# Vector-engine order of weight-slab splitting and accumulator waits in the gated part of each pooling group

A Trainium2 kernel in raw Bass, reviewed for correctness before it was run.

## The reference

~~~python
import jax, jax.numpy as jnp
from jax import lax
import numpy as np
import math
D_MODEL = 2048
BATCH = 1
SEQ = 256
DEPTH = 2
CHUNK = 64
QBLOCK = 128
N_A_LAYERS = DEPTH // 2
N_B_LAYERS = DEPTH - N_A_LAYERS
EXPAND = 2
W_A = EXPAND * D_MODEL
POOL_WINDOWS = (2, 4, 8, 16)
N_POOL_GROUPS = len(POOL_WINDOWS)
G_A = W_A // N_POOL_GROUPS
N_HEADS = 16
QK_NOPE = 128
QK_ROPE = 64
QK_HEAD = QK_NOPE + QK_ROPE
V_HEAD = 128
KV_LORA = 512
Q_LORA = 512
W_B = N_HEADS * V_HEAD
ROPE_THETA = 10000.0
EPS = 1e-6
def rmsnorm(x, g):
    x32 = x.astype(jnp.float32)
    r = x32 * lax.rsqrt(jnp.mean(x32 * x32, axis=-1, keepdims=True) + EPS)
    return (r * g.astype(jnp.float32)).astype(x.dtype)
def rope_tables(positions):
    inv = ROPE_THETA ** (-jnp.arange(0, QK_ROPE, 2, dtype=jnp.float32) / QK_ROPE)
    ang = positions.astype(jnp.float32)[..., None] * inv
    return jnp.cos(ang), jnp.sin(ang)
def apply_rope(t, cos, sin):
    c = cos[:, :, None, :].astype(t.dtype)
    s = sin[:, :, None, :].astype(t.dtype)
    t1, t2 = t[..., : QK_ROPE // 2], t[..., QK_ROPE // 2:]
    return jnp.concatenate([t1 * c - t2 * s, t2 * c + t1 * s], axis=-1)
def qk_norm_rope(t, g, cos, sin):
    t = rmsnorm(t, g)
    return jnp.concatenate([t[..., :QK_NOPE], apply_rope(t[..., QK_NOPE:], cos, sin)], axis=-1)
def causal_mean_pool(u, w):
    B, S, C = u.shape
    u32 = u.astype(jnp.float32)
    c0 = jnp.concatenate([jnp.zeros((B, 1, C), jnp.float32), jnp.cumsum(u32, axis=1)], axis=1)
    padded = jnp.pad(c0, ((0, 0), (w - 1, 0), (0, 0)))
    window_sum = c0[:, 1:] - padded[:, :S]
    count = jnp.minimum(jnp.arange(1, S + 1, dtype=jnp.float32), float(w))
    return (window_sum / count[None, :, None]).astype(u.dtype)
def pool_mixer_layer(x, norm_g, w_in, w_group, scale, w_out):
    B, S, _ = x.shape
    h = rmsnorm(x, norm_g)
    proj = h @ w_in
    u, gate = proj[..., :W_A], proj[..., W_A:]
    u = u.reshape(B, S, N_POOL_GROUPS, G_A)
    pooled = jnp.stack(
        [causal_mean_pool(u[:, :, gi], w) - u[:, :, gi] for gi, w in enumerate(POOL_WINDOWS)],
        axis=2)
    y = jnp.einsum('bsgc,gcd->bsgd', pooled, w_group).reshape(B, S, W_A) * scale
    y = y * jax.nn.silu(gate)
    return x + y @ w_out
def shared_kv(x, kv_norm_g, kv_w_a, kv_latent_g, kv_w_b, k_norm_g, cos, sin):
    B, S, _ = x.shape
    h = rmsnorm(x, kv_norm_g)
    ckv = h @ kv_w_a
    c, k_rope = ckv[..., :KV_LORA], ckv[..., KV_LORA:]
    c = rmsnorm(c, kv_latent_g)
    kv = (c @ kv_w_b).reshape(B, S, N_HEADS, QK_NOPE + V_HEAD)
    k_nope, v = kv[..., :QK_NOPE], kv[..., QK_NOPE:]
    k_rope = jnp.broadcast_to(k_rope[:, :, None, :], (B, S, N_HEADS, QK_ROPE))
    k = qk_norm_rope(jnp.concatenate([k_nope, k_rope], axis=-1), k_norm_g, cos, sin)
    return k, v
def chunk_causal_attention(q, k, v):
    S = q.shape[1]
    scale = QK_HEAD ** -0.5
    outs = []
    for i in range(S // QBLOCK):
        q0, k_end = i * QBLOCK, (i + 1) * QBLOCK
        s = jnp.einsum('bqhd,bkhd->bhqk', q[:, q0:k_end], k[:, :k_end],
                       preferred_element_type=jnp.float32) * scale
        q_chunk = (q0 + jnp.arange(QBLOCK)) // CHUNK
        k_chunk = jnp.arange(k_end) // CHUNK
        mask = k_chunk[None, :] <= q_chunk[:, None]
        s = jnp.where(mask[None, None], s, -1e30)
        p = jax.nn.softmax(s, axis=-1).astype(v.dtype)
        outs.append(jnp.einsum('bhqk,bkhd->bqhd', p, v[:, :k_end]))
    return jnp.concatenate(outs, axis=1)
def mla_layer(x, k, v, norm_g, w_in, q_latent_g, w_q_b, q_norm_g, w_out, cos, sin):
    B, S, _ = x.shape
    h = rmsnorm(x, norm_g)
    proj = h @ w_in
    q_lat, gate = proj[..., :Q_LORA], proj[..., Q_LORA:]
    q = (rmsnorm(q_lat, q_latent_g) @ w_q_b).reshape(B, S, N_HEADS, QK_HEAD)
    q = qk_norm_rope(q, q_norm_g, cos, sin)
    o = chunk_causal_attention(q, k, v).reshape(B, S, W_B)
    return x + (o * jax.nn.silu(gate)) @ w_out
def first_inputs(seed: int = 0) -> dict:
    key = jax.random.key(seed)
    ks = jax.random.split(key, 24)
    f32 = jnp.float32
    def w(k, shape, fan_in):
        return jax.random.normal(k, shape, f32) * (fan_in ** -0.5)
    def gain(k, shape):
        return 1.0 + 0.02 * jax.random.normal(k, shape, f32)
    x = jax.random.normal(ks[0], (BATCH, SEQ, D_MODEL), f32)
    offsets = jax.random.randint(ks[1], (BATCH,), 0, 64, dtype=jnp.int32) * CHUNK
    positions = (offsets[:, None] + jnp.arange(SEQ, dtype=jnp.int32)[None, :]).astype(jnp.int32)
    return {
        "x": x,
        "positions": positions,
        "a_norm_g": gain(ks[2], (N_A_LAYERS, D_MODEL)),
        "a_w_in": w(ks[3], (N_A_LAYERS, D_MODEL, 2 * W_A), D_MODEL),
        "a_w_group": w(ks[4], (N_A_LAYERS, N_POOL_GROUPS, G_A, G_A), G_A),
        "a_scale": gain(ks[5], (N_A_LAYERS, W_A)),
        "a_w_out": w(ks[6], (N_A_LAYERS, W_A, D_MODEL), W_A),
        "kv_norm_g": gain(ks[7], (D_MODEL,)),
        "kv_w_a": w(ks[8], (D_MODEL, KV_LORA + QK_ROPE), D_MODEL),
        "kv_latent_g": gain(ks[9], (KV_LORA,)),
        "kv_w_b": w(ks[10], (KV_LORA, N_HEADS * (QK_NOPE + V_HEAD)), KV_LORA),
        "k_norm_g": gain(ks[11], (QK_HEAD,)),
        "b_norm_g": gain(ks[12], (N_B_LAYERS, D_MODEL)),
        "b_w_in": w(ks[13], (N_B_LAYERS, D_MODEL, Q_LORA + W_B), D_MODEL),
        "b_q_latent_g": gain(ks[14], (N_B_LAYERS, Q_LORA)),
        "b_w_q_b": w(ks[15], (N_B_LAYERS, Q_LORA, N_HEADS * QK_HEAD), Q_LORA),
        "b_q_norm_g": gain(ks[16], (N_B_LAYERS, QK_HEAD)),
        "b_w_out": w(ks[17], (N_B_LAYERS, W_B, D_MODEL), W_B),
    }
def first_block(x, positions, a_norm_g, a_w_in, a_w_group, a_scale, a_w_out,
              kv_norm_g, kv_w_a, kv_latent_g, kv_w_b, k_norm_g,
              b_norm_g, b_w_in, b_q_latent_g, b_w_q_b, b_q_norm_g, b_w_out):
    cos, sin = rope_tables(positions)
    k = v = None
    for layer in range(DEPTH):
        if layer < N_A_LAYERS:
            x = pool_mixer_layer(x, a_norm_g[layer], a_w_in[layer], a_w_group[layer],
                                 a_scale[layer], a_w_out[layer])
        else:
            if layer == N_A_LAYERS:
                k, v = shared_kv(x, kv_norm_g, kv_w_a, kv_latent_g, kv_w_b, k_norm_g, cos, sin)
            j = layer - N_A_LAYERS
            x = mla_layer(x, k, v, b_norm_g[j], b_w_in[j], b_q_latent_g[j], b_w_q_b[j],
                          b_q_norm_g[j], b_w_out[j], cos, sin)
    return x
DEPTH_2 = 1
HEAD_DIM = 64
A_HEADS = 16
A_KV_HEADS = 2
WINDOW = 128
BLOCK = 128
B_HEADS = 16
KV_RANK = 256
IDX_HEADS = 16
IDX_DIM = 64
TOPK_MAX = 256
NUM_BUCKETS = 32
MAX_DISTANCE = 128
D_FF = 5632
CONV_WIDTH = 3
NEG_INF = -1e30
IDX_SCALE = IDX_DIM ** -0.5 * IDX_HEADS ** -0.5
MIX_WIDTH = (A_HEADS + B_HEADS) * HEAD_DIM
A_Q = A_HEADS * HEAD_DIM
A_KV = A_KV_HEADS * HEAD_DIM
B_Q = B_HEADS * HEAD_DIM
I_Q = IDX_HEADS * IDX_DIM
IN_WIDTH = A_Q + 2 * A_KV + B_Q + KV_RANK + I_Q + IDX_DIM + IDX_HEADS
SPLIT_POINTS = (
    A_Q,
    A_Q + A_KV,
    A_Q + 2 * A_KV,
    A_Q + 2 * A_KV + B_Q,
    A_Q + 2 * A_KV + B_Q + KV_RANK,
    A_Q + 2 * A_KV + B_Q + KV_RANK + I_Q,
    A_Q + 2 * A_KV + B_Q + KV_RANK + I_Q + IDX_DIM,
)
def rms_norm(x, g):
    xf = x.astype(jnp.float32)
    y = xf * lax.rsqrt(jnp.mean(xf * xf, axis=-1, keepdims=True) + EPS)
    return (y * g.astype(jnp.float32)).astype(x.dtype)
def rel_bucket(dist):
    n = jnp.maximum(dist, 0)
    max_exact = NUM_BUCKETS // 2
    nf = jnp.maximum(n, 1).astype(jnp.float32)
    large = max_exact + (jnp.log(nf / max_exact) / math.log(MAX_DISTANCE / max_exact)
                         * (NUM_BUCKETS - max_exact)).astype(jnp.int32)
    large = jnp.minimum(large, NUM_BUCKETS - 1)
    return jnp.where(n < max_exact, n, large)
def swa_attention(q, k, v, sinks, rel_table):
    Bsz, T, H, D = q.shape
    nblk = T // BLOCK
    G = H // A_KV_HEADS
    qb = q.reshape(Bsz, nblk, BLOCK, A_KV_HEADS, G, D)
    pad = ((0, 0), (BLOCK, 0), (0, 0), (0, 0))
    kp = jnp.pad(k, pad).reshape(Bsz, nblk + 1, BLOCK, A_KV_HEADS, D)
    vp = jnp.pad(v, pad).reshape(Bsz, nblk + 1, BLOCK, A_KV_HEADS, D)
    kb = jnp.concatenate([kp[:, :-1], kp[:, 1:]], axis=2)
    vb = jnp.concatenate([vp[:, :-1], vp[:, 1:]], axis=2)
    s = jnp.einsum('bnqkgd,bnskd->bnkgqs', qb, kb).astype(jnp.float32) * (D ** -0.5)
    i = jnp.arange(BLOCK, dtype=jnp.int32)[:, None]
    j = jnp.arange(2 * BLOCK, dtype=jnp.int32)[None, :]
    dist = i + BLOCK - j
    in_window = (dist >= 0) & (dist < WINDOW)
    key_pos = jnp.arange(nblk, dtype=jnp.int32)[:, None, None] * BLOCK - BLOCK + j[None]
    valid = in_window[None] & (key_pos >= 0)
    bias = jnp.transpose(rel_table[rel_bucket(dist)], (2, 0, 1))
    bias = bias.reshape(A_KV_HEADS, G, BLOCK, 2 * BLOCK).astype(jnp.float32)
    s = jnp.where(valid[None, :, None, None], s + bias[None, None], NEG_INF)
    sink = sinks.astype(jnp.float32).reshape(A_KV_HEADS, G)[None, None, :, :, None, None]
    m = jnp.maximum(jnp.max(s, axis=-1, keepdims=True), sink)
    e = jnp.exp(s - m)
    p = e / (jnp.sum(e, axis=-1, keepdims=True) + jnp.exp(sink - m))
    o = jnp.einsum('bnkgqs,bnskd->bnqkgd', p.astype(v.dtype), vb)
    return o.reshape(Bsz, T, H * D)
def dsa_attention(q, c_kv, w_uk, w_uv, q_idx, k_idx, w_idx, rel_table):
    Bsz, T, H, D = q.shape
    nblk = T // BLOCK
    topk = min(TOPK_MAX, T // 4)
    scale = D ** -0.5
    key_pos = jnp.arange(T, dtype=jnp.int32)
    def one_block(blk):
        start = blk * BLOCK
        qpos = start + jnp.arange(BLOCK, dtype=jnp.int32)
        qi = lax.dynamic_slice_in_dim(q_idx, start, BLOCK, axis=1)
        wi = lax.dynamic_slice_in_dim(w_idx, start, BLOCK, axis=1)
        qb = lax.dynamic_slice_in_dim(q, start, BLOCK, axis=1)
        dots = jnp.einsum('bqhd,bsd->bqhs', qi, k_idx).astype(jnp.float32)
        index_score = jnp.einsum('bqh,bqhs->bqs', wi.astype(jnp.float32),
                                 jax.nn.relu(dots)) * IDX_SCALE
        causal = key_pos[None, :] <= qpos[:, None]
        index_score = jnp.where(causal[None], index_score, NEG_INF)
        _, sel = lax.top_k(index_score, topk)
        c_sel = jax.vmap(lambda ck, ix: ck[ix])(c_kv, sel)
        q_lat = jnp.einsum('bqhd,hrd->bqhr', qb, w_uk)
        s = jnp.einsum('bqhr,bqkr->bqhk', q_lat, c_sel).astype(jnp.float32) * scale
        dist = qpos[None, :, None] - sel
        bias = jnp.moveaxis(rel_table[rel_bucket(dist)], -1, 2).astype(jnp.float32)
        s = jnp.where((dist >= 0)[:, :, None, :], s + bias, NEG_INF)
        p = jax.nn.softmax(s, axis=-1).astype(c_sel.dtype)
        o_lat = jnp.einsum('bqhk,bqkr->bqhr', p, c_sel)
        o = jnp.einsum('bqhr,hrd->bqhd', o_lat, w_uv)
        return o.reshape(Bsz, BLOCK, H * D)
    out = lax.map(one_block, jnp.arange(nblk, dtype=jnp.int32))
    return jnp.transpose(out, (1, 0, 2, 3)).reshape(Bsz, T, H * D)
def conv_ffn(h, w_up, conv_w, conv_b, w_down):
    u, g = jnp.split(h @ w_up, 2, axis=-1)
    u = lax.conv_general_dilated(
        u, conv_w[:, None, :], window_strides=(1,), padding=((CONV_WIDTH - 1, 0),),
        dimension_numbers=('NWC', 'WIO', 'NWC'), feature_group_count=D_FF) + conv_b
    return (jax.nn.silu(u) * g) @ w_down
def second_inputs(seed: int = 0) -> dict:
    key = jax.random.key(seed)
    ks = jax.random.split(key, 20)
    f32 = jnp.float32
    nrm = lambda k, shape, s: jax.random.normal(k, shape, f32) * s
    return {
        "x": nrm(ks[0], (BATCH, SEQ, D_MODEL), 1.0),
        "c": nrm(ks[1], (BATCH, D_MODEL), 1.0),
        "w_mod": nrm(ks[2], (DEPTH_2, D_MODEL, 6 * D_MODEL), D_MODEL ** -0.5),
        "b_mod": nrm(ks[3], (DEPTH_2, 6 * D_MODEL), 0.02),
        "norm_attn": 1.0 + nrm(ks[4], (DEPTH_2, D_MODEL), 0.02),
        "w_in": nrm(ks[5], (DEPTH_2, D_MODEL, IN_WIDTH), D_MODEL ** -0.5),
        "attn_sinks": nrm(ks[6], (DEPTH_2, A_HEADS), 0.5),
        "kv_norm": 1.0 + nrm(ks[7], (DEPTH_2, KV_RANK), 0.02),
        "w_uk": nrm(ks[8], (DEPTH_2, B_HEADS, KV_RANK, HEAD_DIM), KV_RANK ** -0.5),
        "w_uv": nrm(ks[9], (DEPTH_2, B_HEADS, KV_RANK, HEAD_DIM), KV_RANK ** -0.5),
        "rel_bias": nrm(ks[10], (NUM_BUCKETS, A_HEADS + B_HEADS), 0.3),
        "w_out": nrm(ks[11], (DEPTH_2, MIX_WIDTH, D_MODEL), MIX_WIDTH ** -0.5),
        "norm_ffn": 1.0 + nrm(ks[12], (DEPTH_2, D_MODEL), 0.02),
        "w_up": nrm(ks[13], (DEPTH_2, D_MODEL, 2 * D_FF), D_MODEL ** -0.5),
        "conv_w": nrm(ks[14], (DEPTH_2, CONV_WIDTH, D_FF), CONV_WIDTH ** -0.5),
        "conv_b": nrm(ks[15], (DEPTH_2, D_FF), 0.02),
        "w_down": nrm(ks[16], (DEPTH_2, D_FF, D_MODEL), D_FF ** -0.5),
        "norm_final": 1.0 + nrm(ks[17], (D_MODEL,), 0.02),
    }
def second_block(x, c, w_mod, b_mod, norm_attn, w_in, attn_sinks, kv_norm, w_uk, w_uv,
              rel_bias, w_out, norm_ffn, w_up, conv_w, conv_b, w_down, norm_final):
    Bsz, T, _ = x.shape
    rel_a = rel_bias[:, :A_HEADS]
    rel_b = rel_bias[:, A_HEADS:]
    c_act = jax.nn.silu(c)
    for l in range(DEPTH_2):
        mod = c_act @ w_mod[l] + b_mod[l]
        sh1, sc1, g1, sh2, sc2, g2 = [m[:, None, :] for m in jnp.split(mod, 6, axis=-1)]
        h = rms_norm(x, norm_attn[l]) * (1.0 + sc1) + sh1
        qa, ka, va, qb, ckv, qi, ki, wi = jnp.split(h @ w_in[l], SPLIT_POINTS, axis=-1)
        qa = qa.reshape(Bsz, T, A_HEADS, HEAD_DIM)
        ka = ka.reshape(Bsz, T, A_KV_HEADS, HEAD_DIM)
        va = va.reshape(Bsz, T, A_KV_HEADS, HEAD_DIM)
        qb = qb.reshape(Bsz, T, B_HEADS, HEAD_DIM)
        ckv = rms_norm(ckv, kv_norm[l])
        qi = qi.reshape(Bsz, T, IDX_HEADS, IDX_DIM)
        out_a = swa_attention(qa, ka, va, attn_sinks[l], rel_a)
        out_b = dsa_attention(qb, ckv, w_uk[l], w_uv[l], qi, ki, wi, rel_b)
        mix = jnp.concatenate([out_a, out_b], axis=-1) @ w_out[l]
        x = x + g1 * mix
        h = rms_norm(x, norm_ffn[l]) * (1.0 + sc2) + sh2
        x = x + g2 * conv_ffn(h, w_up[l], conv_w[l], conv_b[l], w_down[l])
    return rms_norm(x, norm_final)
def setup_inputs(seed=0):
    out = dict(first_inputs(seed))
    for name, value in second_inputs(seed + 1).items():
        if name != "x":
            out[name + "_2"] = value
    return out
def reference(
    x, positions, a_norm_g, a_w_in, a_w_group, a_scale, a_w_out, kv_norm_g, kv_w_a, kv_latent_g,
    kv_w_b, k_norm_g, b_norm_g, b_w_in, b_q_latent_g, b_w_q_b, b_q_norm_g, b_w_out, c_2,
    w_mod_2, b_mod_2, norm_attn_2, w_in_2, attn_sinks_2, kv_norm_2, w_uk_2, w_uv_2, rel_bias_2,
    w_out_2, norm_ffn_2, w_up_2, conv_w_2, conv_b_2, w_down_2, norm_final_2,
):
    x = first_block(
        x, positions, a_norm_g, a_w_in, a_w_group, a_scale, a_w_out, kv_norm_g, kv_w_a,
        kv_latent_g, kv_w_b, k_norm_g, b_norm_g, b_w_in, b_q_latent_g, b_w_q_b, b_q_norm_g,
        b_w_out,
    )
    return second_block(
        x, c_2, w_mod_2, b_mod_2, norm_attn_2, w_in_2, attn_sinks_2, kv_norm_2, w_uk_2, w_uv_2,
        rel_bias_2, w_out_2, norm_ffn_2, w_up_2, conv_w_2, conv_b_2, w_down_2, norm_final_2,
    )
_drawn_inputs = setup_inputs
def setup_inputs(seed=0):
    import zlib
    import numpy as np
    out = dict(_drawn_inputs(seed))
    spreads = {}
    factors = {'a_norm_g': 3.294,
     'a_scale': 4.562,
     'kv_norm_g': 8.0,
     'kv_latent_g': 8.0,
     'k_norm_g': 8.0,
     'b_norm_g': 8.0,
     'b_q_latent_g': 8.0,
     'b_q_norm_g': 8.0,
     'norm_attn_2': 17.196,
     'attn_sinks_2': 64.0,
     'kv_norm_2': 64.0,
     'norm_ffn_2': 33.792,
     'conv_b_2': 62.104,
     'norm_final_2': 7.812,
     'b_mod_2': 3.54,
     'rel_bias_2': 8.0}
    for name, (base, spread) in spreads.items():
        noise = np.random.default_rng([zlib.crc32(name.encode()), seed]).standard_normal(out[name].shape)
        drawn = base * np.exp(spread * noise) if base else spread * noise
        out[name] = __import__('jax').numpy.asarray(drawn.astype(out[name].dtype))
    for name, factor in factors.items():
        out[name] = (out[name] * factor).astype(out[name].dtype)
    return out
~~~

## The kernel before

This version deadlocked:

~~~text
DeadlockException: Deadlock detected!
simulate(): machine quiescent with 40 timeline(s) still parked — deadlock:
  core 0 I-1623: parked on SemWait { wait: SyncWait { sync_type: semaphore, id: 209, ant_name: Some("mod_used"), wait_mode: sem_ge_imm, wait_value: Some(11), wait_reg: None }, receive_overhead_ns: 8 }
  core 0 I-2203: parked on SemWait { wait: SyncWait { sync_type: semaphore, id: 100, ant_name: Some("raw_landed0"), wait_mode: sem_ge_imm, wait_value: Some(128), wait_reg: None }, receive_overhead_ns: 4 }
  core 0 I-253: parked on SemWait { wait: SyncWait { sync_type: semaphore, id: 105, ant_name: Some("lo_ready"), wait_mode: sem_ge_imm, wait_value: Some(29), wait_reg: None }, receive_overhead_ns: 0 }
  core 0 I-5106: parked on SemWait { wait: SyncWait { sync_type: semaphore, id: 108, ant_name: Some("acc_taken1"), wait_mode: sem_ge_imm, wait_value: Some(3), wait_reg: None }, receive_overhead_ns: 11 }
  core 0 I-9342: parked on DeviceAcquire { device: Engine { engine: PE, component: WAIT_STAGE }, role: OTHER, parts: DeviceParts { mask: 65535, mode: 0 } }
  core 0 I-9342: parked on SemWait { wait: SyncWait { sync_type: semaphore, id: 105, ant_name: Some("lo_ready"), wait_mode: sem_ge_imm, wait_value: Some(29), wait_reg: None }, receive_overhead_ns: 29 }
  core 0 I-9343: parked on DeviceAcquire { device: Engine { engine: PE, component: WAIT_STAGE }, role: OTHER, parts: DeviceParts { mask: 65535, mode: 0 } }
[cut]
~~~

Parts that the change does not touch are left out, as marked.

~~~python
from contextlib import ExitStack
import numpy as np
import concourse.bass as bass
from concourse import mybir
F32 = mybir.dt.float32
F32R = mybir.dt.float32r
I32 = mybir.dt.int32
ALU = mybir.AluOpType
ACT = mybir.ActivationFunctionType
AX = mybir.AxisListType
P = 128
TOK = 256
HALVES = TOK // P
D = 2048
KD = D // P
EPS = 1e-6
NEG = -1e30
POOL_WINDOWS = (2, 4, 8, 16)
GROUPS = len(POOL_WINDOWS)
W_A = 2 * D
G_A = W_A // GROUPS
PAD = max(POOL_WINDOWS)
HEADS = 16
NOPE, ROPE, VD, LORA = 128, 64, 128, 512
QK = NOPE + ROPE
CHUNK = 64
PAIRS = HEADS // 2
HD = 64
TILES = HEADS * HD // P
RANK = 256
TOPK = 64
WINDOW = 128
BUCKETS = 32
DFF = 5632
KF = DFF // P
FBLOCKS = DFF // 512
IDX_SCALE = HD ** -0.5 * HEADS ** -0.5
COL_QA, COL_KA, COL_VA, COL_QB, COL_C, COL_QI, COL_KW = 0, 1024, 1152, 1280, 2304, 2560, 3584
KW = HD + HEADS
T_KA, T_VA, T_QB, T_C, T_QI = COL_KA // P, COL_VA // P, COL_QB // P, COL_C // P, COL_QI // P
PROJ = COL_KW // P
N_VEC = 29
RING = 4
AHEAD = 3
SLAB_K = 2
SLAB_N = 512
SLAB = SLAB_K * SLAB_N
SC = P + TOK
V_A_NORM, V_A_SCALE, V_KV_NORM, V_KV_LAT, V_B_NORM, V_Q_LAT = 0, 16, 48, 64, 68, 84
V_NORM_ATTN, V_C, V_KV_NORM2, V_KN, V_QN, V_KR, V_QR, V_KRS, V_QRS = 88, 104, 120, 122, 123, 124, 125, 126, 127
V_BMOD, V_NORM_FFN, V_NORM_FIN, V_CONV, V_CONVB = 128, 224, 240, 256, 256 + 3 * KF
V_ROWS = V_CONVB + KF
TWO_PI_A = 6.28125
TWO_PI_B = float(np.float32(np.round((2 * np.pi - TWO_PI_A) * 2 ** 21) / 2 ** 21))
TWO_PI_C = float(2 * np.pi - TWO_PI_A - TWO_PI_B)
ROUND = 1.5 * 2 ** 23
PI_CLAMP = 3.1415925
def constants():
# ... lines 59 to 70 left out
    parts["rcount"] = np.tile(np.concatenate([1 / np.minimum(t + 1, w) for w in POOL_WINDOWS])[None], (P, 1))
    parts["rwindow"] = np.tile(np.array([1 / w for w in POOL_WINDOWS])[None], (P, 1))
    parts["inv_freq"] = np.tile(np.float32(10000.0) ** (-np.arange(0, ROPE, 2, dtype=np.float32) / np.float32(ROPE)), 4)[:, None]
# ... lines 74 to 81 left out
    parts["onehot"] = onehot
    cols, at = {}, 0
    for name, a in parts.items():
        cols[name] = (at, at + a.shape[1])
        at += a.shape[1]
    return np.ascontiguousarray(np.concatenate([a.astype(np.float32) for a in parts.values()], 1)), cols
SB_END = 229344
LOW, MOD_AT, W_AT, MID, H_AT, FAR = 16512, 73824, 82048, 114816, 148288, 181056
MOD_RING = 3
MOD_RAW_AT = SB_END - MOD_RING * 4096
GROUP_AT = [0] + [40 + 56 * g for g in range(GROUPS)]
MOD_TILES = 2 * KD
MOD_FROM = (4, 70, 130, 190, 255, 319)
MOD_END = (64, 124, 184, 249, 313, 377)
# ... lines 96 to 110 left out
def two_block_kernel(nc, t, out, cols):
    fixed = ExitStack()
    with fixed:
        def home(start, end):
            at = [start]
            def sb(name, shape, dt=F32):
                tile = nc.alloc_sbuf_tensor_at(name, shape, dt, offset=at[0])
                at[0] += -(-4 * int(np.prod(shape[1:])) // 32) * 32
                assert at[0] <= end, (name, at[0], end)
                return tile
            return sb
        def sem(name):
            return fixed.enter_context(nc.semaphore(name))
# ... lines 124 to 153 left out
        acc = [fixed.enter_context(nc.psum_tensor(f"acc{s}", [P, 4, TOK], F32)) for s in range(2)]
        sums = fixed.enter_context(nc.psum_tensor("sums", [P, 2, 512], F32))
        side = fixed.enter_context(nc.psum_tensor("side", [P, 2, 512], F32))
        rms_sum, lat_sum = sums[:, 0, 0:TOK], sums[:, 1, 0:TOK]
        acc_banks = [a[:, :, :].rearrange("p (b j) t -> p b (j t)", b=2) for a in acc]
        bias_lines = nc.dram_tensor("bias_lines", [2 * HEADS, P, SC], F32)
# ... lines 160 to 410 left out
        def _(act):
# ... lines 412 to 436 left out
            vec_src = [
# ... lines 438 to 441 left out
                (1, 0, 96, t["b_mod_2"][0]), (1, 96, 16, t["norm_ffn_2"][0]), (1, 112, 16, t["norm_final_2"])]
            for r, at, n, v in vec_src:
                act.dma_start(rows[r][at:at + n, :], v.rearrange("(r c) -> r c", c=P)).then_inc(vec_in, 16)
            act.dma_start(rel[:, :], t["rel_bias_2"][:, :]).then_inc(rel_in, 16)
            act.dma_start(pos[:, :], t["positions"][0:1, :].broadcast_to([P, TOK])).then_inc(pos_in, 16)
# ... lines 447 to 484 left out
            pools = Count()
            def split_to(n):
                split(n - slabs.total())
            def pooled_hi(q):
# ... lines 489 to 499 left out
            for g in range(GROUPS):
                at = GROUP_AT[g]
                if g:
                    split_to(at + 1)
                    y_split(0)
                    split_to(at + 5)
                    y_split(1)
                split_to(at + 15)
                pooled_hi(0)
                split_to(at + 23)
                pooled_hi(1)
                done.step(32 if g else 16)
                macros.step(6 if g else 2)
                for q in range(2):
                    split_to(GROUP_AT[g + 1] - 12 + 8 * q)
                    gate_silu(q)
            at = GROUP_AT[GROUPS]
            split_to(at + 1)
            y_split(0)
            split_to(at + 5)
            y_split(1)
            split_to(at + 20)
            done.step(16)
            macros.step(4)
# ... lines 524 to 715 left out
                    act.wait_ge(idx_added, p - AHEAD + 1)
                act.activation(prob[p % AHEAD][:, :, :], acc_banks[p % 2][:, :, 0:SC], ACT.Relu).then_inc(idx_relu, 1)
            for o in ([kb[:, 4 * n:4 * n + 4, :] for n in range(2)], [vb_tok[:, n, :] for n in range(2)]):
                done.step(2)
                act.wait_ge(slab_used, done.value(RING))
                for n in range(2):
                    s = macros.slot(2)
                    x = acc[s][:, :, :] if len(o[n].shape) == 3 else flat(acc[s][:, :, :])
                    taken(act.activation(o[n], x, ACT.Copy))
                split(2)
            split(16)
            done.step(16)
            macros.step(4)
            attention(1)
            for i in range(2):
                split(8)
                done.step(8)
                macros.step(2)
            squares()
            h_split(3)
            def ff_u():
                act.wait_ge(acc_taken[macros.slot(2)], macros.turn(2, 2))
                macros.step()
                act.activation(conv_silu[:, :, :], conv[:, :, :], ACT.Silu).then_inc(conv_silu_ready, 1)
            def ff_g(a):
                act.wait_ge(acc_taken[macros.slot(2)], macros.turn(2, 2))
                macros.step()
                act.activation(f_hi[a][:, :, :], f_raw[:, :, :], ACT.Copy).then_inc(f_hi_ready, 1)
            split(8)
            ff_u()
            split(8)
            ff_g(0)
            for i in range(FBLOCKS // 2):
                for a in range(2):
                    split(8)
                    ff_u()
                    split(8)
                    ff_g(1 - a)
                    split(8)
                    macros.step(4)
            split(8 - RING)
            macros.step(4)
            squares()
            for m in range(4):
                act.wait_ge(fin_turned, m + 1)
                if m >= 2:
                    act.wait_ge(y_stored[m % 2], 16)
                act.activation(y_tok[m % 2][:, :, :], acc_banks[m % 2], ACT.Copy).then_inc(y_copied, 1)
        @block.vector
        def _(dve):
            slabs, done, macros, norms, lats, steps = (Count() for _ in range(6))
            dve.sem_inc(lo_ready, RING)
            for s in acc_taken:
                dve.sem_inc(s, 1)
            for s in (mod_ready, m_qk):
                dve.sem_inc(s, 1)
            def link(ins):
                steps.step()
                ins.then_inc(dve_step, 1)
                dve.wait_ge(dve_step, steps.value())
            mod_at = Count()
            def mod_tiles():
                while mod_at.total() < mod_due(slabs.total()):
                    n, j = mod_at.total(), mod_at.slot(MOD_TILES)
                    x, o = mod_raw[n % MOD_RING], mod_acc[:, j % 2 * 1024:(j % 2 + 1) * 1024]
                    dve.wait_ge(mod_landed[n % MOD_RING], mod_at.turn(MOD_RING, 1) * 16)
                    if j < 2:
                        if n:
                            dve.wait_ge(mod_summed, n // MOD_TILES)
                        ins = dve.tensor_scalar(o, x[:, :], silu_c[:, 0:1], None, ALU.mult)
                    else:
                        dve.wait_ge(mod_used, n - 1)
                        ins = dve.scalar_tensor_tensor(o, x[:, :], silu_c[:, j // 2:j // 2 + 1], o, ALU.mult, ALU.add)
                    ins.then_inc(mod_used, 1)
                    mod_at.step()
            def split(n):
                for _ in range(n):
                    s = slabs.slot(RING)
                    dve.wait_ge(hi_ready, slabs.value(1))
                    dve.tensor_tensor(w_lo[s][:, :], raw[s][:, :], f32(w_hi[s][:, :]), ALU.subtract).then_inc(lo_ready, 1)
                    slabs.step()
                    mod_tiles()
            def split_queries(n):
                for _ in range(n):
                    s = slabs.slot(RING)
                    dve.wait_ge(hi_ready, slabs.value(1))
                    for o, x, hi in zip(query_parts(w_lo[s], True), query_parts(raw[s], False), query_parts(f32(w_hi[s]), True)):
                        last = dve.tensor_tensor(o, x, hi, ALU.subtract)
                    last.then_inc(lo_ready, 1)
                    slabs.step()
                    mod_tiles()
            def product(n):
                done.step(n)
                dve.wait_ge(slab_used, done.value(RING))
                return macros.slot(2)
            def taken(ins):
                ins.then_inc(acc_taken[macros.slot(2)], 1)
                macros.step()
            def col(c, n=1, rows=P):
                return vec[0:rows, c:c + n]
            link(dve.memset(ones[:, :], 1.0))
            dve.memset(eps[:, :], EPS).then_inc(const_set, 1)
            for m in range(4):
                dve.wait_ge(x_turned, m + 1)
                dve.tensor_copy(xT[:, 4 * m:4 * m + 4, :], acc[m % 2][:, :, :]).then_inc(x_ready, 1)
            split(RING)
            def norm_root():
                norms.step()
                dve.wait_ge(std_ready, norms.value())
                link(dve.reciprocal(rms_inv[:, :], rms_std[:, :]))
            def norm(gain, shift=None, inv=True, hi=h_hi, lo=h_lo):
                first = h_lows.total()
                def part(j):
                    return tmp[j // 2 % 2][:, j % 2 * 2:j % 2 * 2 + 2, :]
                def scaled(j):
                    if j >= 4:
                        dve.wait_ge(h_lo_ready, first + j - 3)
                    for n in range(2):
                        c = 2 * j + n
                        if inv:
                            last = dve.scalar_tensor_tensor(part(j)[:, n, :], xT[:, c, :], gain(c), rms_inv[:, :], ALU.mult, ALU.mult)
                        else:
                            last = dve.tensor_scalar(part(j)[:, n, :], xT[:, c, :], gain(c), None, ALU.mult)
                    last.then_inc(norm_ready, 1)
                def low(j):
                    h_lows.step()
                    dve.wait_ge(h_hi_ready, h_lows.value())
                    c = 2 * j
                    if shift is None:
                        last = dve.tensor_tensor(lo[:, c:c + 2, :], part(j), f32(hi[:, c:c + 2, :]), ALU.subtract)
                    else:
                        for n in range(2):
                            last = dve.scalar_tensor_tensor(lo[:, c + n, :], part(j)[:, n, :], mod[:, shift, c + n:c + n + 1],
                                                            f32(hi[:, c + n, :]), ALU.add, ALU.subtract)
                    last.then_inc(h_lo_ready, 1)
                scaled(0)
                scaled(1)
                for j in range(KD // 2):
                    low(j)
                    if j + 2 < KD // 2:
                        scaled(j + 2)
            h_lows = Count()
            dve.wait_ge(vec_turned, 1)
            dve.tensor_copy(vec[:, :], side[:, 0, 0:V_ROWS]).then_inc(vec_ready, 1)
            link(dve.memset(csum[:, :, 0:PAD], 0.0))
            norm_root()
            norm(lambda c: col(V_A_NORM + c))
            def add_product(n_slabs, m, scale=None):
                s = product(n_slabs)
                if scale is None:
                    taken(dve.tensor_tensor(xT[:, bass.ds(m, 4), :], acc[s][:, :, :], xT[:, bass.ds(m, 4), :], ALU.add))
                else:
                    for n in range(4):
                        x = flat(xT[:, bass.ds(m + n, 1), :])
                        last = dve.scalar_tensor_tensor(x, acc[s][:, n, :], mod[:, scale, bass.ds(m + n, 1)], x, ALU.mult, ALU.add)
                    taken(last)
            mods = Count()
            def take_mod(v):
                mods.step()
                dve.wait_ge(mod_summed, mods.value())
                m = flat(mod[:, bass.ds(v, 1), :])
                dve.tensor_tensor(m, side[:, 1, 0:KD], vec[:, bass.ds(v * KD + V_BMOD, KD)], ALU.add).then_inc(mod_ready, 1)
            dve.wait_ge(table_in, 16)
            dve.wait_ge(csilu_ready, 1)
            pools, ys = Count(), Count()
            def split_to(n):
                split(n - slabs.total())
            def pool(g, q):
                window = POOL_WINDOWS[g]
                s = product(8)
                for n in range(4):
                    last = dve.tensor_tensor_scan(csum[:, n, PAD:PAD + TOK], ones[:, :], acc[s][:, n, :], 0.0, ALU.mult, ALU.add)
                link(last)
                link(dve.tensor_tensor(tmp[q][:, :, :], csum[:, :, PAD:PAD + TOK], csum[:, :, PAD - window:PAD - window + TOK], ALU.subtract))
                rcount = tab("rcount", g * PAD, (g + 1) * PAD).unsqueeze(1).broadcast_to([P, 4, PAD])
                link(dve.tensor_tensor(first16[:, :, :], tmp[q][:, :, 0:PAD], rcount, ALU.mult))
                dve.tensor_tensor(first16[:, :, :], first16[:, :, :], acc[s][:, :, 0:PAD], ALU.subtract)
                dve.scalar_tensor_tensor(tmp[q][:, :, :], tmp[q][:, :, :], tab("rwindow", g, g + 1),
                                         acc[s][:, :, :], ALU.mult, ALU.subtract).then_inc(acc_taken[s], 1)
                dve.wait_ge(acc_taken[s], macros.turn(2, 2))
                macros.step()
                dve.tensor_copy(tmp[q][:, :, 0:PAD], first16[:, :, :]).then_inc(pool_ready, 1)
            def pooled_lo(q):
                pools.step()
                dve.wait_ge(pool_hi_ready, pools.value())
                c = slice(4 * q, 4 * q + 4)
                dve.tensor_tensor(pool_lo[:, c, :], tmp[q][:, :, :], f32(pool_hi[:, c, :]), ALU.subtract).then_inc(pool_lo_ready, 1)
            def gate(g, q):
                s = product(4)
                for n in range(4):
                    last = dve.scalar_tensor_tensor(tmp[q][:, n, :], acc[s][:, n, :], col(V_A_SCALE + 8 * g + 4 * q + n),
                                                    gate_a[:, 4 * q + n, :], ALU.mult, ALU.mult)
                taken(last)
            def y_low(q):
                ys.step()
                dve.wait_ge(y_hi_ready, ys.value())
                c = slice(4 * q, 4 * q + 4)
                dve.tensor_tensor(y_lo[:, c, :], tmp[q][:, :, :], f32(y_hi[:, c, :]), ALU.subtract).then_inc(y_lo_ready, 1)
            def gated(g):
                at = GROUP_AT[g + 1]
                for _ in range(2):
                    done.step(8)
                    dve.wait_ge(acc_taken[macros.slot(2)], macros.turn(2, 2))
                    macros.step()
                split_to(at)
                gate(g, 0)
                split_to(at + 2)
                y_low(0)
                split_to(at + 4)
                gate(g, 1)
                split_to(at + 6)
                y_low(1)
            for g in range(GROUPS):
                at = GROUP_AT[g]
                split_to(at + 12)
                pool(g, 0)
                split_to(at + 16)
                pooled_lo(0)
                split_to(at + 20)
                pool(g, 1)
                split_to(at + 24)
                pooled_lo(1)
                if g:
                    for m in range(4):
                        split_to(at + 24 + 4 * m)
                        add_product(4, 4 * m)
                        if (g, m) in ((1, 3), (2, 3)):
                            take_mod(g - 1)
                gated(g)
            for m in range(4):
                split_to(GROUP_AT[GROUPS] + 8 + 4 * m)
                if m == 0:
                    take_mod(2)
                add_product(4, 4 * m)
            norm(lambda c: col(V_KV_NORM + c), inv=False, hi=hk_hi, lo=hk_lo)
            split(4)
            norm(lambda c: col(V_B_NORM + c), inv=False)
            split(4)
            norm_root()
            inv4 = rms_inv[:, :].unsqueeze(1).broadcast_to([P, 4, TOK])
            def latent(a, k, gain, hi, lo, src=None, inv=lat_inv):
                lats.step()
                dve.wait_ge(lat_std, lats.value())
                link(dve.reciprocal(inv[:, :], rms_std[:, :]))
                for n in range(k):
                    last = dve.scalar_tensor_tensor(a[:, n, :], (src or (lambda n: a[:, n, :]))(n), col(gain + n),
                                                    inv[:, :], ALU.mult, ALU.mult)
                last.then_inc(lat_norm, 1)
                dve.wait_ge(lat_hi_ready, lats.value())
                dve.tensor_tensor(lo[:, :, :], a[:, 0:k, :], f32(hi[:, :, :]), ALU.subtract).then_inc(lat_lo_ready, 1)
            s = product(8)
            taken(dve.tensor_tensor(kq[0][:, :, :], acc[s][:, :, :], inv4, ALU.mult))
            split(1)
            s = product(1)
            taken(dve.tensor_tensor(kr_raw[0:ROPE, :], acc[s][0:ROPE, 0, :], rms_inv[0:ROPE, :], ALU.mult))
            split(2)
            latent(kq[0], 4, V_KV_LAT, c_hi, c_lo)
            split(6)
            dve.wait_ge(lat_lo_ready, 1)
            s = product(8)
            taken(dve.tensor_tensor(kq[0][:, :, :], acc[s][:, :, :], inv4, ALU.mult))
            def rope_angles():
                dve.wait_ge(pos_in, 16)
                link(dve.tensor_copy(angle[2], pos[:, :]))
                link(dve.tensor_scalar(angle[2], angle[2], tab("inv_freq"), None, ALU.mult))
                for n, quarter in ((0, 0.0), (1, 0.25)):
                    link(dve.tensor_scalar(angle[3], angle[2], float(1 / (2 * np.pi)), quarter, ALU.mult, ALU.add))
                    link(dve.tensor_scalar(angle[3], angle[3], ROUND, None, ALU.add))
                    link(dve.tensor_scalar(angle[3], angle[3], -ROUND, None, ALU.add))
                    link(dve.scalar_tensor_tensor(angle[n], angle[3], -TWO_PI_A, angle[2], ALU.mult, ALU.add))
                    link(dve.scalar_tensor_tensor(angle[n], angle[3], -TWO_PI_B, angle[n], ALU.mult, ALU.add))
                    link(dve.scalar_tensor_tensor(angle[n], angle[3], -TWO_PI_C, angle[n], ALU.mult, ALU.add))
                    link(dve.tensor_scalar(angle[n], angle[n], quarter * float(2 * np.pi), None, ALU.add))
                    last = dve.tensor_scalar(angle[n], angle[n], PI_CLAMP, -PI_CLAMP, ALU.min, ALU.max)
                    if n == 0:
                        link(last)
                last.then_inc(angle_ready, 1)
            def rope_keys():
                dve.wait_ge(trig_ready, 1)
                link(dve.tensor_scalar(sin[:, :], sin[:, :], tab("rope_sign"), None, ALU.mult))
                dve.wait_ge(kr_ready, 1)
                dve.scalar_tensor_tensor(kr_rot[:, :], kr_raw[:, :], col(V_KR), cos[:, :], ALU.mult, ALU.mult)
                link(dve.scalar_tensor_tensor(kr_swap[:, :], kr_swap[:, :], col(V_KRS), sin[:, :], ALU.mult, ALU.mult))
                dve.tensor_tensor(kr_rot[:, :], kr_rot[:, :], kr_swap[:, :], ALU.add).then_inc(kr_done, 1)
            dve.wait_ge(line_sum, 1)
            dve.tensor_copy(lines[:, :], side[0:2 * HEADS, 1, 0:SC]).then_inc(line_ready, 1)
            for m in range(4):
                split(8 if m < 3 else 6)
                if m == 3:
                    split_queries(2)
                if m == 1:
                    rope_angles()
                if m == 2:
                    rope_keys()
                s = product(8)
                if m == 1:
                    take_mod(3)
                if m >= 2:
                    dve.wait_ge(gate_ready, m - 1)
                taken(dve.tensor_tensor(tmp[m % 2][:, :, :], acc[s][:, :, :], inv4, ALU.mult))
            latent(kq[0], 4, V_Q_LAT, q_hi, q_lo)
            pairs, heads = Count(), Count()
            def m_take_q(slot):
                pairs.step()
                dve.wait_ge(m_swapped, pairs.value())
                s = product(2)
                dve.tensor_scalar(kq[slot][:, 2:4, :], acc[s][:, 0:2, :], col(V_QN), None, ALU.mult)
                taken(dve.scalar_tensor_tensor(qr[slot][:, :], acc[s][:, 2, :], col(V_QR), cos[:, :], ALU.mult, ALU.mult))
                link(dve.scalar_tensor_tensor(qr_swap[:, :], qr_swap[:, :], col(V_QRS), sin[:, :], ALU.mult, ALU.mult))
                dve.tensor_tensor(qr[slot][:, :], qr[slot][:, :], qr_swap[:, :], ALU.add).then_inc(m_qk, 1)
            def m_take_k(slot):
                dve.wait_ge(m_ksq, pairs.value(1))
                s = product(2)
                taken(dve.tensor_scalar(kq[slot][:, 0:2, :], acc[s][:, 0:2, :], col(V_KN), None, ALU.mult))
                sq = tmp[0][0:ROPE, 0:2, :]
                dve.tensor_tensor(sq, sq, kr_sq[:, :].unsqueeze(1).broadcast_to([ROPE, 2, TOK]), ALU.add).then_inc(m_folded, 1)
            def m_reciprocals():
                dve.wait_ge(m_std, pairs.value())
                dve.reciprocal(m_rinv[:, :], m_root[:, :]).then_inc(m_recip, 1)
            def row_max(mx, pr):
                dve.tensor_reduce(mx[:, 0, :], pr[:, :, 0:P], AX.X, ALU.max)
                link(dve.tensor_reduce(mx[:, 1, :], pr[:, :, P:SC], AX.X, ALU.max))
            def scale_rows(pr, inv):
                dve.tensor_tensor(pr[:, :, 0:P], pr[:, :, 0:P], inv[:, 0, :].unsqueeze(2).broadcast_to([P, 2, P]), ALU.mult)
                return dve.tensor_tensor(pr[:, :, P:SC], pr[:, :, P:SC], inv[:, 1, :].unsqueeze(2).broadcast_to([P, 2, TOK]), ALU.mult)
            def m_soft():
                heads.step()
                dve.wait_ge(m_score, heads.value())
                dve.wait_ge(m_kinv_ready, heads.value())
                for e in range(2):
                    for half, (lo, n) in enumerate(((0, P), (P, TOK))):
                        last = dve.scalar_tensor_tensor(m_prob[:, e, lo:lo + n], side[:, e, lo:lo + n], m_rinv[:, 4 + 2 * e + half:5 + 2 * e + half],
                                                        m_kinv[:, e * TOK:e * TOK + n], ALU.mult, ALU.mult)
                link(last)
                link(dve.tensor_tensor(m_prob[:, :, :], m_prob[:, :, :], tab("chunk_mask").unsqueeze(1).broadcast_to([P, 2, SC]), ALU.add))
                row_max(m_max, m_prob)
                dve.tensor_scalar(m_neg[:, :, :], m_max[:, :, :], -1.0, None, ALU.mult).then_inc(m_max_ready, 1)
            def m_scale():
                dve.wait_ge(m_exp, heads.value())
                link(dve.reciprocal(m_inv[:, :, :], m_sum[:, :, :]))
                scale_rows(m_prob, m_inv).then_inc(m_prob_ready, 1)
            outs = Count()
            def m_gate(p):
                outs.step()
                dve.wait_ge(m_pv, outs.value(2))
                dve.tensor_tensor(flat(m_out[:, :, :]), sums[:, 0, :], flat(gate_b[:, bass.ds(p * 2, 2), :]), ALU.mult)\
                    .then_inc(m_out_ready, 1)
            def m_low(p):
                dve.wait_ge(m_mix_hi, outs.value())
                dve.tensor_tensor(h_lo[:, bass.ds(p * 2, 2), :], m_out[:, :, :], f32(h_hi[:, bass.ds(p * 2, 2), :]), ALU.subtract)\
                    .then_inc(mix_lo, 1)
            m_take_k(0)
            split(2)
            m_take_q(0)
            split_queries(2)
            m_reciprocals()
            split(2)
            m_take_k(1)
            m_soft()
            m_scale()
            for i in range(PAIRS // 2 - 1):
                for a in range(2):
                    m_take_q(1 - a)
                    split_queries(2)
                    m_reciprocals()
                    split(2)
                    m_take_k(a)
                    m_gate(i * 2 + a)
                    m_soft()
                    m_scale()
                    m_low(i * 2 + a)
            m_take_q(1)
            split(2)
            m_reciprocals()
            m_gate(PAIRS - 2)
            m_low(PAIRS - 2)
            m_soft()
            m_scale()
            split(3)
            dve.wait_ge(mix_lo, PAIRS - 1)
            m_gate(PAIRS - 1)
            m_low(PAIRS - 1)
            split(1 + 4)
            add_product(8, 0)
            for m in range(1, 4):
                split(8)
                if m == 1:
                    take_mod(4)
                add_product(8, 4 * m)
            dve.wait_ge(mod_ready, 6)
            dve.scalar_tensor_tensor(gain2[:, :], mod[:, 4, :], 1.0, col(V_NORM_FFN, KD), ALU.add, ALU.mult)
            link(dve.scalar_tensor_tensor(gain1[:, :], mod[:, 1, :], 1.0, col(V_NORM_ATTN, KD), ALU.add, ALU.mult))
            norm_root()
            norm(lambda c: gain1[:, c:c + 1], shift=0)
            for i in range(3):
                split(16)
                done.step(16)
                macros.step(2)
            split(4)
            take_mod(5)
            latent(tmp[1], 2, V_KV_NORM2, lat_hi, lat_lo, src=lambda n: proj[:, T_C + n, :], inv=cos)
            split(4)
            dve.wait_ge(side_done, 1)
            dve.tensor_copy(flat(ka_dup[:, :, :]), side[:, 0, :])
            dve.tensor_copy(flat(va_tok[:, :, :]), side[:, 1, 0:TOK]).then_inc(side_taken, 1)
# ... lines 1121 to 1634 left out
INPUTS = ("x", "positions", "a_norm_g", "a_w_in", "a_w_group", "a_scale", "a_w_out", "kv_norm_g", "kv_w_a", "kv_latent_g",
# ... lines 1636 to 1638 left out
def kernel(**inputs):
# ... lines 1640 to 1645 left out
    dram = {name: nc.dram_tensor(f"in_{name}", a.shape, mybir.dt.from_np(a.dtype), kind="ExternalInput").ap()
            for name, a in arrays.items()}
    out = nc.dram_tensor("out_0", (1, TOK, D), F32, kind="ExternalOutput").ap()
# ... lines 1649 to 1652 left out
~~~

## The change

The first layer streams weight slabs through a ring of four. The scalar engine writes the high part of each slab, the vector engine writes the low part, and the tensor engine consumes both. In `gated(g)` the vector engine must see both gate activations finished before it multiplies them into the group product. The change has it split every slab of the group first, so the gate products can complete while it is still feeding them, and only then wait on `acc_taken`.

~~~diff
--- before.py
+++ after.py
@@ -912,13 +912,13 @@
                 c = slice(4 * q, 4 * q + 4)
                 dve.tensor_tensor(y_lo[:, c, :], tmp[q][:, :, :], f32(y_hi[:, c, :]), ALU.subtract).then_inc(y_lo_ready, 1)
             def gated(g):
                 at = GROUP_AT[g + 1]
+                split_to(at)
                 for _ in range(2):
                     done.step(8)
                     dve.wait_ge(acc_taken[macros.slot(2)], macros.turn(2, 2))
                     macros.step()
-                split_to(at)
                 gate(g, 0)
                 split_to(at + 2)
                 y_low(0)
                 split_to(at + 4)
~~~

## The check

The check is the build for the chip, then a run in the instruction-level simulator with its race detector on. The run must end, and the outputs must be finite and agree with the reference within bounds. The ways it can end:

A. it passes
B. a data race: two accesses to the same memory (SBUF, PSUM or DRAM) that nothing orders, a PSUM bank conflict among them
C. a semaphore race: a wait that different increments can meet, or an increment or clear that is not ordered with a wait and can change what the wait sees
D. deadlock or hang: instructions wait on each other for ever, whether the build finds the cycle, the simulator stops, or the run times out
E. NaN or inf turns up in an output or on the way
F. wrong values: finite, but they differ from the reference by more than the check allows
G. a read of memory that was never written or still holds another tile's data, or an access out of bounds
H. the build refuses the kernel: no space, an operand or instruction that the hardware rules do not allow, or a check of the builder such as low-precision accumulation
I. the chip stops the program with an error

## The review, before the run

**The old stall.** `GROUP_AT` is 0, 40, 96, 152, 208. In group 0, slabs 0–15 are the u products, 16–31 the two gate products and 32–39 the two group products.

The vector engine entered `gated(0)` with 24 slabs split. Its second wait was `acc_taken[1] >= 3`, which is the scalar engine's `gate_silu(1)`. That needs slabs 24–31, whose low parts were never written. The dump agrees: PE waits for `lo_ready >= 29`, which is 4 + 25.

**The new order, group 0.** `split_to(40)` needs the high part of slab 39.
- The scalar engine splits to 28, runs `gate_silu(0)`, splits to 36, runs `gate_silu(1)`, then splits on to 41 before `y_split(0)`. None of these steps needs a vector result that comes after `split_to(40)`.
- Slab 39's ring slot needs slab 35 consumed. Slabs 32–35 need accumulator 0, freed by `gate_silu(0)`, and the pooled low parts, written before `gated`.
- Slabs 36–39 need accumulator 1, freed by `gate_silu(1)`.

Both waits are then reachable: macros 2 and 3 give `turn(2, 2)` = 3 on each semaphore.

**Later groups.** A group with g > 0 has 16 u, 16 output, 16 gate and 8 group slabs, 56 in all. `add_product` for m = 3 runs at `at + 36` and frees accumulator 1 before gate half 1 needs it. The scalar side's `macros.step(6)` plus two `y_split` calls give the same eight macros, so parity holds.

**Modulation tiles inside the moved split.** `mod_tiles` waits on `mod_summed` when a new vector starts at slab 70, 130 or 190. The ends 64, 124 and 184 are product boundaries, so the sums can sit in the PE stream before those starts. In `gated(3)`, `split_to(208)` crosses 190 and needs the third sum, which fits at PE slab 184. `take_mod(2)` comes later, but the fourth sum, which needs it, is only near 249. No `take_mod` changed sides of the moved line.

**Data ordering.**
- `gate_a`: the activation's increment of `acc_taken` is still waited on before `gate(g, 0)`.
- `tmp[q]`: `pooled_lo` waits `pool_hi_ready`, and `y_low` waits `y_hi_ready`, before the buffer is rewritten.
- `w_lo` slots: `hi_ready` follows the consumption of the slab that held the slot.
- `acc_taken`: scalar and vector increments alternate through a PE product that waits on the previous one, so no other increment should satisfy these waits.
- `mod_acc`: the wait `mod_used >= n - 1` covers the previous write of the same half, and `mod_summed` covers its reuse.
- PSUM: `acc` takes four banks, `sums` two and `side` two, eight in all. The Trainium skill's page "PSUM — Partial Sum Buffer" asks that engines be kept apart by bank, and the two accumulators occupy different banks.
- `xT` into the next norm: m = 0 and 1 are ordered through products 2 and 3; chunks from 8 on are read after a wait on `h_lo_ready`.

**Least trusted place.** The tail after group 3 reuses the pattern `split_to(at + 1)`, `y_split(0)`, `split_to(at + 5)`, `y_split(1)`, but slabs from 208 on are now output products that read y. The high part of slab 212 needs slab 208 consumed before `y_split(1)` runs. `split_to(at + 6)` before `y_low(1)` needs slab 209 consumed.

Slabs 208 and 209 hold four contraction chunks, exactly half 0 of y. This works if PE waits for y by half, and it deadlocks if PE waits for both halves first. The readiness semaphores count by half, which suggests the former, but the PE code is not shown. Everything beyond slab 28 also went unrun in the stalled version.

**Numerics, shapes, build.** No operand, arithmetic or allocation changes. The order of accumulation is the same.

Chances: A 0.64, B 0.07, C 0.06, D 0.14, E 0.01, F 0.05, G 0.01, H 0.01, I 0.01.

Forecast: A

## The result

The version failed with a data race.

~~~text
RaceCondition: Single-core race (core 0)
WRITE(kq0_122) without proper synchronization with prior op READ(kq0_122) which is DVE instruction #683, but this WRITE is only synchronized with DVE instructions through #682.
Prior Instruction I-6357 : DVE TensorTensor wait:S[lat_hi_ready]>=2 out=[dt.float32r@q_lo_116_set:[[1024, 128], [1, 1024]]] in=[dt.float32@kq0_122_set:[[1024, 128], [1, 1024]], dt.float32@q_hi_115_set:[[1024, 128], [1, 1024]]] op=AluOpType.subtract  update:S[lat_lo_ready]++1
Current Instruction I-6360 : DVE TensorScalarPtr wait:S[slab_used]>=279 out=[dt.float32@kq0_122_set:[[1024, 128], [1, 512]]] in=[dt.float32@acc1_set:[[1024, 128], [1, 512]], dt.float32@vec_57_set+122:[[432, 128], [1, 1]]] op0=AluOpType.mult reverse0=False op1=AluOpType.bypass reverse1=False apply_transpose=False is_tensor_scalar_addr=False is_scalar_tensor_tensor=False is_tensor_tensor_scan=False negate_second_output=False  update:S[acc_taken1]++1
~~~

## The repair

A later version passed the same check. Against the failing version:

~~~diff
--- before.py
+++ after.py
@@ -1008,18 +1008,19 @@
                 if m == 2:
                     rope_keys()
                 s = product(8)
                 if m == 1:
                     take_mod(3)
                 if m >= 2:
                     dve.wait_ge(gate_ready, m - 1)
                 taken(dve.tensor_tensor(tmp[m % 2][:, :, :], acc[s][:, :, :], inv4, ALU.mult))
             latent(kq[0], 4, V_Q_LAT, q_hi, q_lo)
+            dve.wait_ge(lat_lo_ready, 2)
             pairs, heads = Count(), Count()
             def m_take_q(slot):
                 pairs.step()
                 dve.wait_ge(m_swapped, pairs.value())
                 s = product(2)
                 dve.tensor_scalar(kq[slot][:, 2:4, :], acc[s][:, 0:2, :], col(V_QN), None, ALU.mult)
                 taken(dve.scalar_tensor_tensor(qr[slot][:, :], acc[s][:, 2, :], col(V_QR), cos[:, :], ALU.mult, ALU.mult))
                 link(dve.scalar_tensor_tensor(qr_swap[:, :], qr_swap[:, :], col(V_QRS), sin[:, :], ALU.mult, ALU.mult))
                 dve.tensor_tensor(qr[slot][:, :], qr[slot][:, :], qr_swap[:, :], ALU.add).then_inc(m_qk, 1)
~~~

## Why

**The fault.** The second latent normalisation ends with a read of `kq[0]`, and the next write to `kq[0]` on the same engine does not wait for that read. The last line of `latent` is:

`dve.tensor_tensor(lo[:, :, :], a[:, 0:k, :], f32(hi[:, :, :]), ALU.subtract).then_inc(lat_lo_ready, 1)`

In `latent(kq[0], 4, V_Q_LAT, q_hi, q_lo)`, `a` is `kq[0]` and `k` is 4. This is I-6357: it writes `q_lo`, reads all 1024 columns of `kq0`, and waits for `lat_hi_ready` at 2, the value of the second `latent` call.

The only DVE code that emits anything next is `m_take_k(0)`. It waits on `m_ksq` and `slab_used`, then runs:

`taken(dve.tensor_scalar(kq[slot][:, 0:2, :], acc[s][:, 0:2, :], col(V_KN), None, ALU.mult))`

This is I-6360. Its output is 512 columns, two planes of 256 tokens, and its scalar is `vec` column 122, which is `V_KN`. The slab count agrees:

- The groups take 40 + 3 × 56 = 208 slabs, and the output products after them 16, giving 224.
- The keys and latents take 8 + 1 + 8, giving 241.
- The four gate products take 32, giving 273.
- This product takes 2, giving 275. With the ring's offset of 4 that is 279, the value in the message.

The macro count up to there is 36 + 4 + 3 + 4 = 47, which is odd, hence `acc1`.

**Why the two waits do not help.** The K product comes from the KV latent, so it has no need of `q_lo`. Its `slab_used` count can therefore arrive without anyone having waited for the second `lat_lo_ready`. The tool found that the known progress of DVE ends at #682, one short of the read. That fits the last `scalar_tensor_tensor` of `latent`, whose `lat_norm` increment would lead to the `lat_hi_ready` wait. The PE and ACT code on these paths is left out, so this chain is inferred.

The first `latent` uses the same buffer in the same way, and there the next write is guarded by `dve.wait_ge(lat_lo_ready, 1)`. The second use lacks the counterpart.

**The change under review did not create this.** It touches only `gated`, and the latent lines are the same on both sides. The earlier version stopped with PE waiting for `lo_ready` at 29. Once the split was moved ahead of the waits, execution got as far as slab 275 and exposed a gap that was already there.

**The repair.** `dve.wait_ge(lat_lo_ready, 2)` follows the second `latent`. The second increment in DVE order is attached to I-6357, so reaching 2 shows that the read of `kq[0]` has finished. The lines between the new wait and `m_take_k(0)` only define functions and counters. This orders the two accesses, so it is a cure and not a way of silencing the check. It is the only line the repair changes, and the later version passed, so the move in `gated` stands.

**Not settled.** The evidence does not show which wait carried the knowledge up to #682, nor whether the two accesses overlapped in time.

## On a chip

Nothing shown settles whether a chip would give wrong values. The Trainium skill's page "VectorE: DVE Perf Modes" reports stale data for same-engine reads after writes without a semaphore, and warns that the drain between operations is no data-visibility fence, but it measures no write after a read. Since the Vector queue is strict FIFO, the later write overtaking the earlier read looks unlikely, though that is an inference.

## The review in hindsight

The review forecast A and gave B 0.07. Its account of the old stall and of the new order in `gated` agrees with the runs. The tail it trusted least is not the fault either: the passing version keeps that code and only adds a wait.

The step that went wrong is its "Data ordering" list. It covers `gate_a`, `tmp[q]`, `w_lo`, `acc_taken`, `mod_acc`, PSUM and `xT` into the next norm, and stops there. `kq[0]` never appears. The review did write "Everything beyond slab 28 also went unrun in the stalled version", but it used this only as a caution about the tail. It did not check the buffer reuse in the unchanged latent and attention code behind the stall.

The printed DVE code was enough to raise the suspicion. `kq[0]` is filled and passed to `latent` twice. After the first call, `dve.wait_ge(lat_lo_ready, 1)` stands before the next write. After the second, `m_take_k(0)` writes `kq[0][:, 0:2, :]` with only `m_ksq` and `slab_used` before it. Asking which wait proves the last subtraction finished finds none in the printed code, since a K product has no use for `q_lo`.

## What to carry to other kernels

When a change lifts a deadlock, code behind the old stall that may never have run can now be reached, so its buffer reuse needs the same review as the changed lines. For each buffer that a compute engine writes again, name the semaphore wait or explicit drain that proves its last read finished, even when read and write are on one engine. Where a buffer goes through the same routine twice, compare the waits after each use: a guard after one and not after the other is a strong sign. Where the wait is on a consumer's progress, check that the consumer's own chain of waits includes the completion of the read in question.
